# A change to a kernel

A Trainium2 kernel in raw Bass. Each change is traced through the code before it is run; then its result is given, and at the end why.

## The inputs

From the reference program:

~~~python
D_MODEL = 1024
BATCH = 1
SEQ = 1024
DEPTH = 2
DEC_BATCH = 8
DEC_SEQ = 1
PAST_LEN = 1024
PAGE_SIZE = 128
N_POOL_LAYERS = DEPTH // 2
N_ATTN_LAYERS = DEPTH - N_POOL_LAYERS
POOL_WINDOWS = (2, 4, 8, 16)
POOL_GROUP_W = D_MODEL // len(POOL_WINDOWS)
POOL_HIST = max(POOL_WINDOWS) - 1
D_FF = 2816
CONV_W = 3
ATTN_GROUPS = ((128, 1), (512, 4), (2048, 16))
N_GROUPS = len(ATTN_GROUPS)
HEADS_PER_GROUP = 8
HEAD_DIM = 64
ROT_DIM = HEAD_DIM // 4
ROPE_THETA = 500000.0
ATTN_BLOCK = 128
NORM_EPS = 1e-6
NEG_INF = -1e30
kernel_name = "yoco_pool_dilated_decoder_step"
_drawn_inputs = setup_inputs
def setup_inputs(seed: int = 0) -> dict:
    key = jax.random.key(seed)
    ks = jax.random.split(key, 22)
    f32 = jnp.float32
    def nrm(k, shape, s):
        return jax.random.normal(k, shape, f32) * s
    qkv_w = N_GROUPS * HEADS_PER_GROUP * HEAD_DIM
    out_w = HEADS_PER_GROUP * HEAD_DIM
    kv_shape = lambda win: (DEC_BATCH, min(win, PAST_LEN), 2, HEADS_PER_GROUP, HEAD_DIM)
    return {
        'x_prompt': nrm(ks[0], (BATCH, SEQ, D_MODEL), 1.0),
        'x_sample': nrm(ks[1], (DEC_BATCH, DEC_SEQ, D_MODEL), 1.0),
        'state_pool': nrm(ks[2], (N_POOL_LAYERS, DEC_BATCH, POOL_HIST, D_MODEL), 1.0),
        'state_conv': nrm(ks[3], (DEPTH, DEC_BATCH, CONV_W - 1, 2 * D_FF), 1.0),
        'cache_kv_w128': nrm(ks[4], kv_shape(ATTN_GROUPS[0][0]), 1.0),
        'cache_kv_w512': nrm(ks[5], kv_shape(ATTN_GROUPS[1][0]), 1.0),
        'cache_kv_w2048': nrm(ks[6], kv_shape(ATTN_GROUPS[2][0]), 1.0),
        'g_pool': 1.0 + nrm(ks[7], (N_POOL_LAYERS, D_MODEL), 0.05),
        'w_pool': nrm(ks[8], (N_POOL_LAYERS, len(POOL_WINDOWS), POOL_GROUP_W, POOL_GROUP_W), POOL_GROUP_W ** -0.5),
        'pool_scale': 1.0 + nrm(ks[9], (N_POOL_LAYERS, D_MODEL), 0.05),
        'g_ffn': 1.0 + nrm(ks[10], (DEPTH, D_MODEL), 0.05),
        'w_up': nrm(ks[11], (DEPTH, D_MODEL, 2 * D_FF), D_MODEL ** -0.5),
        'conv_w': nrm(ks[12], (DEPTH, CONV_W, 2 * D_FF), CONV_W ** -0.5),
        'conv_b': nrm(ks[13], (DEPTH, 2 * D_FF), 0.01),
        'w_down': nrm(ks[14], (DEPTH, D_FF, D_MODEL), D_FF ** -0.5),
        'g_kv': 1.0 + nrm(ks[15], (D_MODEL,), 0.05),
        'w_kv': nrm(ks[16], (D_MODEL, 2 * qkv_w), D_MODEL ** -0.5),
        'k_gain': 1.0 + nrm(ks[17], (HEAD_DIM,), 0.05),
        'g_attn': 1.0 + nrm(ks[18], (N_ATTN_LAYERS, D_MODEL), 0.05),
        'w_q': nrm(ks[19], (N_ATTN_LAYERS, D_MODEL, qkv_w), D_MODEL ** -0.5),
        'q_gain': 1.0 + nrm(ks[20], (N_ATTN_LAYERS, HEAD_DIM), 0.05),
        'w_o': nrm(ks[21], (N_ATTN_LAYERS, out_w, D_MODEL), out_w ** -0.5),
    }
def setup_inputs(seed=0):
    import zlib
    import numpy as np
    out = dict(_drawn_inputs(seed))
    spreads = {}
    factors = {'conv_b': 6.611, 'g_attn': 8.0, 'q_gain': 8.0}
    for name, (base, spread) in spreads.items():
        noise = np.random.default_rng([zlib.crc32(name.encode()), seed]).standard_normal(out[name].shape)
        drawn = base * np.exp(spread * noise) if base else spread * noise
        out[name] = jnp.asarray(drawn.astype(out[name].dtype))
    for name, factor in factors.items():
        out[name] = (out[name] * factor).astype(out[name].dtype)
    return out
~~~

## The kernel

This version passes the check below. Parts that the changes do not touch are left out, as marked.

~~~python
from contextlib import ExitStack
import numpy as np
import concourse.bass as bass
import concourse.mybir as mybir
P = 128
D = 1024
T = 1024
NS = 8
N = T + NS
NC = 3
NW = N // NC
HN = N // 2
HB = HN // 2
KH = D // P // 2
KC = D // P
F = 2816
NF = F // P
DW = 384
DEPTH = 2
# ... lines 20 to 25 stand in the diff
HEADS = 8
HD = 64
QW = HEADS * HD
DIL = (1, 4, 16)
HW = QW // 2
OW = QW + 2 * HEADS
SK = 129 + 129 + 65
XS = 32 + NS
EPS = 1e-6
NEG = -1e30
F32 = mybir.dt.float32
F32R = mybir.dt.float32r
# ... lines 38 to 42 left out
def build(nc, a, o):
    with ExitStack() as ctx:
        def sem(name):
            return ctx.enter_context(nc.semaphore(name))
        def sb(name, shape, dt=F32, scope=ctx):
            return scope.enter_context(nc.sbuf_tensor(name, shape, dt))
        ps = ctx.enter_context(nc.psum_tensor("ps", [P, 8, 512], F32))
# ... lines 50 to 58 left out
        w12 = sb("w12", [P, 2, 1024], F32R, rx)
        rx.close()
        sb("over_x", [P, KC, N])
        convh = sb("convh", [P, NF * 2, 32])
        rb = sb("rb", [P, N])
        acc = sb("acc", [P, N])
        sq = sb("sq", [P, 2, 16 + N])
        ident = sb("ident", [P, P])
        ones = sb("ones", [P, P])
        cwT = sb("cwT", [P, DEPTH * 3 * 2 * NF])
        cbT = sb("cbT", [P, DEPTH * 2 * NF])
        gT = sb("gT", [P, 6 * KC])
# ... lines 71 to 78 stand in the diff
        rx = ExitStack()
        stage = sb("stage", [P, 3, 1024], F32, rx)
        rx.close()
        rx = ExitStack()
        sb("over_s", [P, 2, 1024], F32, rx)
        w0a = sb("w0a", [P, 2, 512], F32R, rx)
        rx.close()
        sb("over_stage", [P, 3, 1024])
        r1 = ExitStack()
        xh = sb("xh", [P, KC, N], F32R, r1)
        xl = sb("xl", [P, KC, N], F32R, r1)
        r1.close()
# ... lines 91 to 220 left out
        srow = sq[0:NS, 1, 512:512 + QW]
        selS = samp[:, 0:4]
        sel8 = samp[0:64, 4:12]
        del8 = samp[0:64, 12:20]
        del64 = samp[0:NS, 20:84]
        diag = kc[:, 0, :]
        om1 = rb[:, 0:QW]
        om2 = acc[:, 0:QW]
        onew = rb[0:NS, QW:2 * QW]
        kvs = nc.dram_tensor("kvs", [GROUPS, N, 2, QW], F32, kind="Internal").ap()
        qs = nc.dram_tensor("qs", [GROUPS, N, QW], F32, kind="Internal").ap()
        gs = nc.dram_tensor("gs", [DEPTH, NF, P, N], F32, kind="Internal").ap()
# ... lines 233 to 238 stand in the diff
        x_dma = [sem(f"x_dma{i}") for i in range(4)]
        set0 = sem("set0")
        pro_pe = sem("pro_pe")
        pro_v = sem("pro_v")
        pro_a = sem("pro_a")
        vec = sem("vec")
        ssq = sem("ssq")
        rn = sem("rn")
        rn_a = sem("rn_a")
        scl = sem("scl")
        wp_in, wp_h, wp_l = sem("wp_in"), sem("wp_h"), sem("wp_l")
        tl_p, in_gb = sem("tl_p"), sem("in_gb")
        bd, ds_pe, ds_v, ds_h, ds_l = sem("bd"), sem("ds_pe"), sem("ds_v"), sem("ds_h"), sem("ds_l")
        dif_h, dif_l = sem("dif_h"), sem("dif_l")
        pool_pe, pool_x = sem("pool_pe"), sem("pool_x")
        out_w = sem("out_w")
        tl_out = sem("tl_out")
        split_sq, split_acc = sem("split_sq"), sem("split_acc")
        split_hi, split_lo = sem("split_hi"), sem("split_lo")
        xb_h, xb_l, xb_t, xb_m = (sem("xb_" + n) for n in ("h", "l", "t", "m"))
        x_in = sem("x_in")
        class Split:
            def __init__(self, sq, acc):
                self.sq = sq
# ... lines 263 to 278 stand in the diff
                self.kept = 32 * NF * L
                self.up_in = 32 * NF * L
                self.hi = self.lo = 4 * (NF - 1) * L
                self.s0 = 6 * L
                self.sum = 3 * NF * L
                self.pr = 7 * NF * L
                self.cp = 5 * NF * L
                self.cs = 2 * NF * L
                self.sums = self.ra = L
                self.r = 8 * L
                self.rc = 3 * L
# ... lines 290 to 297 stand in the diff
                self.fin = self.xa = 7 * KH * L
        f_up_in = [sem(f"f_up_in{i}") for i in range(2)]
        f_r, f_ct_pe, f_ct, f_ut, f_silu_ng, f_tap, f_hi, f_lo = (sem("f_" + n) for n in ("r", "ct_pe", "ct", "ut", "silu_ng", "tap", "hi", "lo"))
        f_s0h, f_s0l, f_sum, f_pr, f_cp, f_cs, f_rp, f_rc = (sem("f_" + n) for n in (
            "s0h", "s0l", "sum", "pr", "cp", "cs", "rp", "rc"))
        f_sums, f_ra = sem("f_sums"), sem("f_ra")
        f_a, f_b, f_conv, f_prod, f_kept = (sem("f_" + n) for n in ("a", "b", "conv", "prod", "kept"))
        sums_in = sem("sums_in")
        f_wd_in = [sem(f"f_wd_in{i}") for i in range(4)]
        f_dh, f_dl = sem("f_dh"), sem("f_dl")
        f_dn, f_fin, f_xa = sem("f_dn"), sem("f_fin"), sem("f_xa")
# ... lines 309 to 376 left out
        def high_done(L, b, k):
            return (xb_h, 7 * KH * L + SPLITS[L].index((b, k)) + 1)
        def low_done(L, b, k):
            return (xb_l, 7 * KH * L + SPLITS[L].index((b, k)) + 1)
        def sum_done(L, t, k):
            return (xb_t, 4 * KH * L + SUMS[L].index((t, k)) + 1)
# ... lines 383 to 411 left out
        def act_high(act, L, b, k):
# ... lines 413 to 416 left out
            if b[0] == "T":
# ... lines 418 to 420 left out
            nc.scalar.activation(blocks[b][0][:, k, :], src, ACT.Copy, scale=scale).then_inc(xb_h, 1)
        def act_scaled(act, L, k):
            act.wait_ge(*spilled(L, KH + k))
            act.wait_ge(split_sq, split[2 * L].sq + XORDER[L].index(KH + k) + 1)
            r = half(x[:, KH + k, :], 1)
            nc.scalar.activation(r, r, ACT.Copy, scale=xgain(L, KH + k)).then_inc(xb_m, 1)
# ... lines 427 to 460 left out
        def sp_start(sp):
            sp.dma_start(ident[:, :], a["ident"]).then_inc(in_id, 16)
# ... lines 463 to 482 left out
            for L in range(DEPTH):
                sp.dma_start(o["conv_sample"][L, :, 0, :], a["state_conv"][L, :, 1, :]).then_inc(out_w, 16)
# ... lines 485 to 488 left out
        def pe_start(pe):
            pe.wait_ge(in_id, 16)
            for g in range(16):
# ... lines 492 to 494 left out
                for i in range(4):
                    d = 4 * (g % 2) + i
                    mm = pe.transpose(ps[:, g % 8, i * P:(i + 1) * P], xin[:, g // 2, d * P:(d + 1) * P], ident[:, :])
# ... lines 498 to 500 left out
            for d in range(KC):
                mm = pe.transpose(ps[:, 0, d * NS:(d + 1) * NS], xsin[:, d * P:(d + 1) * P], ident[0:NS, 0:NS])
# ... lines 503 to 505 left out
            pe.transpose(ps[:, 1, 0:48], vC[:, :], ident[0:48, 0:48])
            pe.transpose(ps[:, 1, 48:136], vB[:, :], ident[0:88, 0:88])
            for i in range(3):
                mm = pe.transpose(ps[:, 1, 136 + 88 * i:224 + 88 * i], vA[:, i, :], ident[0:88, 0:88])
            mm.then_inc(pro_pe, 1)
            pe.wait_ge(in_ch, 16)
            for q in range(3):
                pe.wait_ge(*((pro_v, 7) if q == 1 else (pro_a, 6 + q // 2)))
                for i in range(CH * q, min(CH * (q + 1), 2 * NF)):
                    c = i - CH * q
                    mm = pe.transpose(ps[:, 3 + q, 32 * c:32 * c + 32], chin[:, i * P:(i + 1) * P], ident[0:32, 0:32])
                mm.then_inc(pro_pe, 1)
        def pro_copy(g):
# ... lines 519 to 521 left out
            if g == 16:
                return [(x[:, :, T:N], ps[:, 0, 0:KC * NS].rearrange("p (i n) -> p i n", i=KC))]
# ... lines 524 to 543 left out
        def dve_start(v):
# ... lines 545 to 573 left out
            def low(c):
# ... lines 575 to 577 left out
                nc.vector.scalar_tensor_tensor(
                    out=dl[:, c % 4, 0:T].rearrange("p (b n) -> p b n", b=2), in0=ps[:, b:b + 2, :],
                    scalar=gT[:, G_POOL + c:G_POOL + c + 1],
                    in1=dh[:, c % 4, 0:T].bitcast(F32).rearrange("p (b n) -> p b n", b=2), op0=ALU.mult,
                    op1=ALU.subtract).then_inc(dif_l, 1)
            def low_samples(c):
                v.wait_ge(ds_h, c + 1)
                nc.vector.tensor_tensor(dl[:, c % 4, T:N], hsum[:, c, :], dh[:, c % 4, T:N].bitcast(F32),
# ... lines 586 to 636 left out
        def act_start(act):
# ... lines 638 to 640 left out
            def turned(g, s):
                act.wait_ge(pro_pe, g + 1)
                for dst, src in pro_copy(g):
                    nc.scalar.activation(dst, src, ACT.Copy).then_inc(s, 1)
# ... lines 645 to 660 left out
            nc.scalar.activation(wh[:, 1:3, :], stage[:, 1:3, :], ACT.Copy).then_inc(wp_h, 1)
            def high(c):
# ... lines 663 to 665 left out
                nc.scalar.activation(dh[:, c % 4, 0:T].rearrange("p (b n) -> p b n", b=2), ps[:, b:b + 2, :], ACT.Copy,
                                     scale=gT[:, G_POOL + c:G_POOL + c + 1]).then_inc(dif_h, 1)
            def high_samples(c):
                act.wait_ge(ds_v, 2)
                nc.scalar.activation(dh[:, c % 4, T:N], hsum[:, c, :], ACT.Copy).then_inc(ds_h, 1)
# ... lines 671 to 777 left out
        def up_src(L, half_, part, f):
            w = a["w_up"][L].rearrange("(k p) n -> p k n", p=P)
            return w[:, KH * part:KH * part + KH, bass.ds(f * P + half_ * F, P)]
        def paired(L, i):
            return i == 6 or (L == 1 and i in (3, 5))
        def steps_before(L, i):
            return sum(NP - 2 if paired(L, j) else NP - 1 for j in range(i))
        def step_done(S, n):
            i, p = n // NP, n % NP
            if p < NP - 2 or (p == NP - 2 and not paired(S.L, i)):
# ... lines 788 to 809 left out
        AH, AL = slice(0, 512), slice(512, 1024)
# ... lines 811 to 814 left out
        def sp_down(sp, L, S, n):
            i, p = n // NP, n % NP
            name, slot = PRODUCTS[i], slot_of(n)
            w = a["w_down"][L]
            r0, r1_ = slice(p * P, (p + 1) * P), slice((NP + p) * P, (NP + p + 1) * P)
# ... lines 820 to 822 left out
            if name in ("P1", "P3", "P2"):
                xsrc = half(gs[L, p if name == "P1" else NP + p], 0 if name == "P3" else 1)
# ... lines 825 to 832 left out
            if i in (1, 3):
                sp.wait_ge(sums_in, summed(L, max(NP + p + 1, W_ROUND[p] + 3) if i == 1 else NP + p + 5))
# ... lines 835 to 842 left out
        def sp_ffn(sp, L, S, begin, done):
# ... lines 844 to 856 left out
            def keep(f):
                sp.wait_ge(f_prod, f + (S.prod + 1))
                sp.dma_start(gs[L, bass.ds(f, 1)].rearrange("o p n -> p (o n)"), cb[:, :]).then_inc(f_kept, 16)
                sp.wait_ge(f_silu_ng, 2 * f + (S.silu + 2))
                sp.dma_start(gneg[L, bass.ds(f, 1)].rearrange("o p n -> p (o n)"), gn[:, :]).then_inc(f_kept, 16)
# ... lines 862 to 875 left out
            with sp.Fori(1, NF - 2) as f:
# ... lines 877 to 880 left out
            keep(NF - 3)
            sp.wait_ge(f_pr, product_done(S, NF - 1, "P1"))
            for n in range(4):
                sp_down(sp, L, S, n)
            keep(NF - 2)
            for n in range(4, 8):
                sp_down(sp, L, S, n)
            sp_down(sp, L, S, 8)
            keep(NF - 1)
            backs = {NP * i + (4 if i == 1 else 2) + 2 * d: (i, d) for i in range(1, 4) for d in range(KH)}
            for n in range(9, NSTEPS):
# ... lines 892 to 897 stand in the diff
                    for d in range(4):
                        sp.wait_ge(*spilled(L, 4 + d))
                if n in (11, 12):
                    for d in range(2):
                        x_back(0, 2 * (n - 11) + d)
        def act_w0(act, S, part):
            out, src, ready = {"A11": (w0a[:, 0, :], stage[:, 0, AH], (f_up_in[0], S.up_in + 32)),
                               "s31": (w31[:, 0, :], rb[:, 0:1024], (f_sum, sums_of(S, 0, "s31"))),
                               "s2": (wa[:, 0, :], s0[:, :], (f_sum, sums_of(S, 0, "s2"))),
                               "A12": (w0x[:, 0, :], stage[:, 1, AH], (f_up_in[1], S.up_in + 32))}[part]
            act.wait_ge(*ready)
            nc.scalar.activation(out, src, ACT.Copy).then_inc(f_s0h, 1)
# ... lines 910 to 985 left out
        def act_copy_e1(act, S, f):
# ... lines 987 to 989 left out
            nc.scalar.activation(bank2(2), bank2(0), ACT.Copy).then_inc(f_cp, 1)
        def act_copy_u2(act, S, f):
# ... lines 992 to 994 left out
            nc.scalar.activation(cols2(half(acc, 0)), bank2(2), ACT.Copy).then_inc(f_cp, 1)
        def act_copy_c11(act, S, f):
            act.wait_ge(f_pr, product_done(S, f, "P2"))
            nc.scalar.activation(cols2(ua[:, 2:2 + HN]), bank2(0), ACT.Copy).then_inc(f_cp, 1)
        def act_copy_u3(act, S, f):
            act.wait_ge(f_pr, product_done(S, f, "P7"))
            nc.scalar.activation(cols2(half(acc, 1)), bank2(2), ACT.Copy).then_inc(f_cp, 1)
        def act_copy_c21(act, S, f):
# ... lines 1003 to 1005 left out
            nc.scalar.activation(cols2(ub[:, 2:2 + HN]), bank2(2), ACT.Copy, scale=-1.0).then_inc(f_cp, 1)
        def act_high_w(act, out, src, ready):
            act.wait_ge(*ready)
            nc.scalar.activation(out, src, ACT.Copy).then_inc(f_hi, 1)
        def act_blocks(act, S, Sx):
# ... lines 1011 to 1018 left out
            nc.scalar.activation(w0a[:, 0, :], stage[:, 1, AL], ACT.Copy).then_inc(f_s0h, 1)
# ... lines 1020 to 1027 left out
            nc.scalar.activation(w0x[:, 0, :], s0[:, :], ACT.Copy).then_inc(f_s0h, 1)
# ... lines 1029 to 1038 left out
            for i in range(2):
                nc.scalar.activation(rb[:, 512 * i:512 * i + 512], ps[:, 7 - i, :], ACT.Copy).then_inc(f_rc, 1)
# ... lines 1041 to 1044 left out
            nc.scalar.activation(rb[:, T:N], ps[:, 7, 0:NS], ACT.Copy).then_inc(f_rc, 1)
        def pe_product(pe, S, w_hi, w_lo, b, bank, first, pre=None):
            hi, lo = blocks[b]
            parts = []
            for k in range(KH):
                cols = slice(k * P, (k + 1) * P)
                parts += three(w_hi[:, cols], w_lo[:, cols], hi[:, k, :], lo[:, k, :])
# ... lines 1052 to 1058 left out
        def pe_ffn(pe, L, S, Sx, done):
# ... lines 1060 to 1067 left out
            for c in range(2):
                mm = pe.matmul(ps[:, 2 + c, 0:HB], ident[:, :], cwT[:, 0:HB], start=True, stop=True)
# ... lines 1070 to 1095 left out
            for i in range(8):
                mm = pe.matmul(ps[:, 7 - i // 4, i % 4 * P:(i % 4 + 1) * P], rtok[:, i:i + 1].to_broadcast([P, P]), ident[:, :],
# ... lines 1098 to 1108 left out
            pe.matmul(ps[:, 7, 0:NS], rtok[0:NS, 8:9].to_broadcast([NS, P]), ident[0:NS, 0:NS], start=True,
                      stop=True).then_inc(f_rp, 1)
            def body(f, last, tails):
# ... lines 1112 to 1115 left out
                pe.wait_ge(f_cp, copied(S, f, "e1"))
                pe_product(pe, S, w24[:, 0, AH], w24[:, 1, AH], "T2", 2, False)
                pe.wait_ge(f_lo, weights(S, f, "A12"))
                pe_product(pe, S, w12[:, 0, AH], w12[:, 1, AH], "B21", 0, False)
                pe_conv_tails(pe, S, tails[0])
                pe.wait_ge(f_cp, copied(S, f, "u2"))
                pe_product(pe, S, w31[:, 0, AH], w31[:, 1, AH], "T3", 2, False)
                if not last:
                    p1(f + 1)
                pe.wait_ge(f_cs, 2 * f + (S.cs + 1))
                pe_product(pe, S, w24[:, 0, AL], w24[:, 1, AL], "B22", 4, False)
                pe_conv_tails(pe, S, tails[1])
# ... lines 1128 to 1136 stand in the diff
                i, p, slot = n // NP, n % NP, slot_of(n)
                cols = slice(d * P, (d + 1) * P)
                for j, (w, m) in enumerate(three(dwh[slot][:, cols], dwl[slot][:, cols], dxh[slot], dxl[slot])):
                    for c in range(2):
                        mm = pe.matmul(ps[:, 2 * d + c, 0:HB], w, m[:, c * HB:(c + 1) * HB],
                                       start=(i in FRESH and p == 0 and j == 0), stop=(last and j == 2), skip_group_check=True)
                return mm
            def ready(n):
                pe.wait_ge(f_dl, S.dl + 2 * n + 2)
            def free(i, d):
                if i:
                    pe.wait_ge(f_xa, S.xa + KH * (i - 1) + d + 1)
                    if L == 1 and i in (4, 6):
                        result_copied(pe, RESULT_AT[i - 1], d)
                elif d < 2:
                    pe.wait_ge(f_cp, copied(S, NF - 1, "C21" if d else "C11"))
# ... lines 1153 to 1159 stand in the diff
                for d in range(KH):
                    if p == 0:
                        free(i, d)
                    mm = one(n, d, p == NP - 1)
                    if p == NP - 1:
                        mm.then_inc(f_fin, 1)
                if p < NP - 1:
                    mm.then_inc(f_dn, 1)
            def last_two(i):
                n = NP * i + NP - 2
                ready(n)
                ready(n + 1)
# ... lines 1172 to 1180 left out
            for d in range(3):
                free(0, d)
                one(0, d, False)
            ready(1)
            for d in range(3):
                one(1, d, False)
            pe_conv_tails(pe, S, TAILS[NF, 0])
            free(0, 3)
            one(0, 3, False).then_inc(f_dn, 1)
            one(1, 3, False).then_inc(f_dn, 1)
            for i in range(7):
                for p in range(2 if i == 0 else 0, NP - 2 if paired(L, i) else NP):
# ... lines 1193 to 1225 stand in the diff
            dve_s31(v, sq[:, 0, 0:1024])
        def dve_w_low31(v, S, f):
            dve_low_w(v, w31[:, 1, :], sq[:, 0, 0:1024], w31[:, 0, :], (f_hi, weights(S, f, "s31")), f_lo)
        def dve_w_s24(v, S, f):
            v.wait_ge(f_sum, sums_of(S, f, "s31"))
            nc.vector.tensor_tensor(sq[:, 1, 0:512], sq[:, 0, 512:1024], stage[:, 0, AH], ALU.add).then_inc(f_sum, 1)
            v.wait_ge(f_sum, sums_of(S, f, "s2"))
            nc.vector.tensor_tensor(sq[:, 1, 512:1024], sq[:, 1, 0:512], stage[:, 1, AH], ALU.add).then_inc(f_sum, 1)
        def dve_c22(v, S, f):
            v.wait_ge(f_cp, copied(S, f, "U3"))
            if not (isinstance(f, int) and f == 0):
                v.wait_ge(f_ut, 2 * f + S.ut)
# ... lines 1238 to 1249 left out
        def dve_tap(v, L, S, f, h, t):
            c, u = (cb, ub) if h else (ca, ua)
            own = 2 * h if t == 1 else 1 + 2 * h
            w = cwT[:, bass.ds(f + ((L * 3 + t) * 2 * NF + h * NF), 1)]
            if t == 1:
                v.wait_ge(f_tap, 2 * f + (S.tap + 1 + h))
            else:
                v.wait_ge(f_conv, 8 * f + (S.conv + own))
            nc.vector.scalar_tensor_tensor(out=c[:, 0:T], in0=u[:, t:t + T], scalar=w, in1=c[:, 0:T],
# ... lines 1259 to 1261 left out
            past = convh[:, bass.ds(f + h * NF, 1), L * 2 * NS + t:(L + 1) * 2 * NS:2].rearrange("p o s -> p (o s)")
            nc.vector.scalar_tensor_tensor(out=c[:, T:N], in0=past, scalar=w, in1=c[:, T:N],
# ... lines 1264 to 1268 left out
        def dve_ffn(v, L, S):
# ... lines 1270 to 1293 left out
            with v.Fori(2, NF - 1) as f:
# ... lines 1295 to 1306 left out
        def dve_down(v, S, n):
            i, slot = n // NP, slot_of(n)
# ... lines 1309 to 1319 left out
        def act_down(act, S, n):
            i, slot = n // NP, slot_of(n)
            act.wait_ge(f_wd_in[n % 4], S.wd_in[n % 4] + 32 * (n // 4) + 32)
            act.wait_ge(*((f_pr, product_done(S, NF - 1, "P5" if n < 4 else "P4")) if n < 8 else step_done(S, n - 4)))
            nc.scalar.activation(dwh[slot], dwr[slot], ACT.Copy).then_inc(f_dh, 1)
            nc.scalar.activation(dxh[slot], dxr[slot], ACT.Copy, scale=-1.0 if i == 1 else 1.0).then_inc(f_dh, 1)
# ... lines 1326 to 1334 left out
        T_LAGS = {0: 2, 1: 1, NP: 2, NP + 1: 1, NP + 4: 1, NP + 5: 1}
        def sums_begun(it):
            return 16 * (sum(n for lag, n in W_LAGS.items() if it - lag in W_ROUND) +
                         sum(n for lag, n in T_LAGS.items() if it - lag in range(NP)))
        def summed(L, it):
            return L * sum(sums_begun(k) for k in range(SUM_ROUNDS)) + sum(sums_begun(k) for k in range(it + 1))
        def pool_sums(q, L, S):
# ... lines 1342 to 1346 left out
            def blocks_of(p):
                return (w[p * P:(p + 1) * P, :], w[(NP + p) * P:(NP + p + 1) * P, :],
                        *(wsum[L, i, p * P:(p + 1) * P, :] for i in range(4)))
            for it in range(SUM_ROUNDS):
# ... lines 1351 to 1358 left out
                for lag in W_LAGS:
                    if it - lag not in W_ROUND:
                        continue
                    a1, a2, s1, s2, s3, s4 = blocks_of(W_ROUND.index(it - lag))
# ... lines 1363 to 1376 left out
                for lag in T_LAGS:
                    p = it - lag
                    if not 0 <= p < NP:
# ... lines 1380 to 1386 left out
                    elif lag == NP:
                        copy(t2, t1)
                        add(t3, half(gs[L, NP + p], 0))
                    elif lag == NP + 1:
                        add(t2, half(gs[L, NP + p], 0))
                    elif lag == NP + 4:
                        copy(t4, t2)
                    else:
                        add(t4, gneg[L, NP + p])
        def act_split_quad(act, S, Sx, i, d):
# ... lines 1397 to 1404 left out
            nc.scalar.activation(quadrant(xh, i, d), quadrant(x, i, d), ACT.Copy).then_inc(split_hi, 1)
# ... lines 1406 to 1421 left out
        def adds_after(S, i):
            return NP * (i + 1) + (1 if paired(S.L, i) else 2)
        def act_downs(act, S):
            for n in range(4, NSTEPS):
# ... lines 1426 to 1435 left out
        def split_quads_at(e, S, n, split_quad):
            for i in (3, 4, 5):
                d = n - NP * (i + 1) - 3
                if 0 <= d < KH:
                    split_quad(e, S, split[1], i, d)
        def dve_downs(v, S):
            for n in range(4, NSTEPS):
                dve_down(v, S, n)
                for i in range(6):
                    if n != adds_after(S, i):
                        continue
                    for d in range(KH):
                        add_x(v, S, i, d)
                        if S.L == 1 and i in RESULT_AT and d == 2:
                            copy_result(v, RESULT_AT[i], 1)
                    if S.L == 1 and i in RESULT_AT:
                        copy_result(v, RESULT_AT[i], 3)
# ... lines 1453 to 1459 stand in the diff
                    act.wait_ge(f_prod, f + S.prod)
                    act.wait_ge(f_kept, 32 * f + S.kept)
# ... lines 1462 to 1469 stand in the diff
            def negated(f, h):
                act.wait_ge(f_prod, f + (S.prod + 1))
                nc.scalar.activation(gn[:, :], half(cb, h), ACT.Copy, scale=-1.0).then_inc(f_silu_ng, 1)
            def body(f, last, tails, h=1):
# ... lines 1474 to 1481 stand in the diff
                act.wait_ge(f_conv, 8 * f + (S.conv - 2))
                act_copy_c11(act, S, f)
                silu(f - 1)
                if last:
                    act_down(act, S, 0)
                act_conv_tails(act, L, S, tails[0])
                act_copy_u3(act, S, f)
                if not last:
                    act_high_w(act, w31[:, 0, :], sq[:, 0, 0:1024], (f_sum, sums_of(S, f + 1, "s31")))
                    negated(f - 1, h)
                    act.wait_ge(f_pr, product_done(S, f, "P3"))
                    act_high_w(act, w24[:, 0, :], sq[:, 1, 0:1024], (f_sum, sums_of(S, f + 1, "s4")))
                else:
                    act_down(act, S, 1)
                    negated(f - 1, 1)
                    act_down(act, S, 2)
                    act_down(act, S, 3)
                act_conv_tails(act, L, S, tails[1])
# ... lines 1500 to 1513 stand in the diff
        RESULTS = ([[(1, (5, 6, 7))]], [[(1, (0, 1, 2, 3))], [(0, (0, 1, 2, 3))]], [[(0, (4, 5, 6, 7))], [(1, (4,))]])
        def result_cols(D1, d):
            return slice((KH * D1 + d) * P, (KH * D1 + d + 1) * P)
        def result_copies(r, d):
            out = []
            for c, parts in enumerate(RESULTS[r]):
                for D1, tiles in parts:
                    out.append((yst[:, tiles[0]:tiles[-1] + 1, result_cols(D1, d)],
                                ps[:, 2 * d + c, 0:len(tiles) * P].rearrange("p (i n) -> p i n", n=P)))
            if r != 1:
                out.append((yst[0:NS, 8, result_cols(1 if r == 0 else 0, d)], ps[0:NS, 2 * d + r // 2, 3 * P:4 * P]))
            return out
        def pe_result(pe, r, d):
            pe.wait_ge(f_xa, ffn[1].xa + KH * (3, 5, 6)[r] + d + 1)
            for c, parts in enumerate(RESULTS[r]):
                for D1, tiles in parts:
                    for k, t in enumerate(tiles):
                        mm = pe.transpose(ps[:, 2 * d + c, k * P:(k + 1) * P], x[:, KH * D1 + d, t * P:(t + 1) * P], ident[:, :])
            if r != 1:
                mm = pe.transpose(ps[0:NS, 2 * d + r // 2, 3 * P:4 * P], x[:, (KH if r == 0 else 0) + d, T:N], ident[:, :])
# ... lines 1534 to 1539 left out
        def copy_result(e, r, d):
            e.wait_ge(wo_y_pe, EARLY + KC + KH * r + d + 1)
            for dst, src in result_copies(r, d):
                if d % 2:
                    nc.vector.tensor_copy(dst, src).then_inc(y_v, 1)
                else:
                    nc.scalar.activation(dst, src, ACT.Copy).then_inc(y_a, 1)
        STORES = sum(2 * (len(p) + (r != 1)) for r, p in enumerate(RESULTS))
        def store_result(e, r, d):
            for i in (d - 1, d):
                result_copied(e, r, i)
            for parts in RESULTS[r]:
                for D1, tiles in parts:
                    cols = slice((KH * D1 + d - 1) * P, (KH * D1 + d + 1) * P)
                    e.dma_start(o["y_prompt"][0][tiles[0] * P:(tiles[-1] + 1) * P, cols].rearrange("(i p) n -> p i n", p=P),
                                yst[:, tiles[0]:tiles[-1] + 1, cols]).then_inc(y_out, 16)
            if r != 1:
                D1 = 1 if r == 0 else 0
                cols = slice((KH * D1 + d - 1) * P, (KH * D1 + d + 1) * P)
                e.dma_start(o["y_sample"][:, 0, cols], yst[0:NS, 8, cols]).then_inc(y_out, 16)
        MT = [P] * 8 + [NS]
        K0 = 5
        def pj_src(u, part, g, later):
# ... lines 1563 to 1566 left out
            return w[later:][bass.ds(g, 1), :, 2 * part:2 * part + 2, :].rearrange("o p k n -> p (o k) n")
        def sp_project(sp):
# ... lines 1569 to 1574 left out
            def body(g, last):
                for u in range(3):
                    for t in range(9):
                        G = 27 * g + 9 * u + t
                        M = MT[t]
# ... lines 1580 to 1585 left out
                        rows = slice(t * P, t * P + M)
                        dst = qs[bass.ds(g, 1), rows, :] if u == 1 else kvs[bass.ds(g, 1), rows, u // 2, :]
                        sp.dma_start(dst.rearrange("o p n -> (o p) n"), kn[0:M, t % 3, :]).then_inc(rows_out[t % 3], 16)
                        if last and u != 1:
                            kept = o["kv_w2048_prompt"][0, rows] if t < 8 else o["kv_w2048_sample"][:, 0]
# ... lines 1591 to 1597 left out
            for m, n in ((1, NSTEPS - 1), (0, NSTEPS), (2, NSTEPS)):
# ... lines 1599 to 1607 left out
            with sp.Fori(0, GROUPS - 1) as g:
# ... lines 1609 to 1615 left out
        def pj_piece(e, g, m, act):
# ... lines 1617 to 1622 left out
            for i in range(2):
# ... lines 1624 to 1632 left out
                if act:
                    ins = nc.scalar.activation(hi, w, ACT.Copy, scale=sc_)
# ... lines 1635 to 1642 left out
        def act_project(act):
# ... lines 1644 to 1647 left out
            def sample_low(g, u):
                act.wait_ge(pj_v, 27 * g + 9 * u + K0 + 8)
                nc.scalar.activation(srow, ps[32:XS, 2, :], ACT.Copy).then_inc(pj_k, 1)
            def body(g, last):
                for u in range(3):
                    for t in range(9):
                        for m in pieces_at(u, t, last):
                            pj_piece(act, g, m, True)
                        M, G = MT[t], 27 * g + 9 * u + t
# ... lines 1657 to 1671 left out
            with act.Fori(0, GROUPS - 1) as g:
                body(g, False)
            body(GROUPS - 1, True)
        def dve_project(v):
# ... lines 1676 to 1682 left out
            nc.vector.tensor_copy(xs[:, :, 0:NS], xh[:, :, T:N].bitcast(F32)).then_inc(pj_x, 1)
            v.wait_ge(split_lo, split[1].lo + 4 * KH)
            nc.vector.tensor_copy(xs[:, :, 32:XS], xl[:, :, T:N].bitcast(F32)).then_inc(pj_x, 1)
# ... lines 1686 to 1689 left out
            def body(g, last):
                for u in range(3):
                    for t in range(9):
# ... lines 1693 to 1696 left out
                        M, G = MT[t], 27 * g + 9 * u + t
# ... lines 1698 to 1724 left out
            with v.Fori(0, GROUPS - 1) as g:
                body(g, False)
            body(GROUPS - 1, True)
        def dve_masks(v):
            v.wait_ge(in_mask, 16)
            nc.vector.tensor_copy(identb[:, :], ident[:, :]).then_inc(at_mk, 1)
# ... lines 1731 to 1738 left out
        def pool_project(q):
# ... lines 1740 to 1742 left out
            with q.Fori(0, GROUPS) as g:
# ... lines 1744 to 1762 left out
        def pe_project(pe):
            def body(g, first, last=False):
                for u in range(3):
                    for t in range(9):
# ... lines 1767 to 1769 left out
                        M, G, tok = MT[t], 27 * g + 9 * u + t, slice(t * P, t * P + MT[t])
# ... lines 1771 to 1800 left out
            with pe.Fori(1, GROUPS - 1) as g:
# ... lines 1802 to 1807 left out
        def tile_rows(src, s):
            g, n, r, _ = STEPS[s]
            if g == 0:
                return [(slice(0, P), src[n * P:(n + 1) * P, :])]
            if g == 1:
                return [(slice(0, P), src.rearrange("(m r) c -> r m c", r=4)[r, n * P:(n + 1) * P, :])]
            v = src.rearrange("(u r) c -> r u c", r=16)
            return [(slice(64 * e, 64 * e + 64), v[2 * n + e]) for e in range(2)]
# ... lines 1816 to 1829 left out
        WIN = (128, 512, T)
        KV_PARTS = [(g, r, min(P, N - r), name) for g, name in enumerate(("kv_w128", "kv_w512"))
                    for r in range(T - WIN[g], N, P)]
# ... lines 1833 to 1842 left out
        def sp_attention(sp):
            sp.wait_ge(pj_pe, 27 * GROUPS)
            def load_q(s):
                if s >= 2:
                    sp.wait_ge(at_tp, 2 * s - 3)
                for part, src in tile_rows(qs[STEPS[s][0], 0:T], s):
                    sp.dma_start(qt[part, s % 2, :], src).then_inc(at_q[s % 2], 16)
            def load_kv(s):
                if s >= 5:
                    sp.wait_ge(at_o, 2 * s - 6 if STEPS[s - 4][3] else 2 * s - 8)
                for part, src in tile_rows(kvs[STEPS[s][0], 0:T].rearrange("t c n -> t (c n)"), s):
                    sp.dma_start(kvt[part, s % 5, :], src).then_inc(at_kv[s % 3], 16)
            def load_sample(n):
                s, g = n // 3, n % 3
                if g == 0:
                    if s >= 2:
                        sp.wait_ge(sm_p, n - 3)
                    sp.dma_start(qb[:, s % 2, :, :], qs[:, T + s, :].partition_broadcast(P)).then_inc(sm_q[s % 2], 16)
# ... lines 1861 to 1870 left out
            for g in range(GROUPS):
                sp.dma_start(qn[:, g, :], qs[g, T:N, :]).then_inc(in_new, 16)
                sp.dma_start(stage[0:NS, g, :], kvs[g, T:N].rearrange("t c n -> t (c n)")).then_inc(in_new, 16)
            sp.dma_start(samp[:, :], a["samp"]).then_inc(in_new, 16)
            for s in range(NSTEP + 3):
# ... lines 1876 to 1884 left out
                if 4 <= s < 4 + len(KV_PARTS):
                    g, first, rows, name = KV_PARTS[s - 4]
                    dst = (o[name + "_prompt"][0] if first < T else o[name + "_sample"][:, 0]).rearrange("t c h e -> t c (h e)")
                    at = first - (T - WIN[g]) if first < T else 0
                    sp.dma_start(dst[at:at + rows], kvs[g, first:first + rows]).then_inc(out_w, 16)
# ... lines 1890 to 1920 left out
        def pe_first_turns(pe):
            pe.wait_ge(at_q[0], moved(0, 2))
            for hp in range(4):
                mm = pe.transpose(ps[:, 7, hp * P:(hp + 1) * P], qt0[:, hp * P:(hp + 1) * P], ident[:, :])
            mm.then_inc(at_tp, 1)
            pe.wait_ge(at_kv[0], 16)
            for hp in range(4):
                mm = pe.transpose(ps[:, 6, hp * P:(hp + 1) * P], kvt0[:, hp * P:(hp + 1) * P], ident[:, :])
# ... lines 1929 to 1935 left out
        def pe_attention(pe):
            def turn(tile, s):
                for hp in range(4):
                    mm = pe.transpose(ps[:, 7, hp * P:(hp + 1) * P], tile[:, hp * P:(hp + 1) * P], ident[:, :])
# ... lines 1940 to 1948 left out
            def scores(i):
# ... lines 1950 to 1962 left out
                for pair in range(2):
                    for w, slot in enumerate(slots):
                        for odd in range(2):
                            part = slice(64 * odd, 64 * odd + 64)
# ... lines 1967 to 1972 left out
            def turn_p(i):
# ... lines 1974 to 1977 left out
                for n in range(8 if wide(i) else 4):
                    mm = pe.transpose(ps[:, 4 + n // 4, n % 4 * P:(n % 4 + 1) * P], prob[:, i % 2, n * P:(n + 1) * P],
                                      ident[:, :])
# ... lines 1981 to 2006 left out
            for i in range(NH + 2):
# ... lines 2008 to 2015 left out
                if i == H_SM:
# ... lines 2017 to 2019 left out
                    for g in range(GROUPS):
                        pe.transpose(ps[0:64, 5, g * P:g * P + KEYS[g]], sc[0:KEYS[g], g * 64:(g + 1) * 64],
                                     ident[0:KEYS[g], 0:KEYS[g]])
# ... lines 2023 to 2026 left out
                if i == H_SM + 2:
                    pe.wait_ge(sm_st, 3)
                    for g in range(GROUPS):
                        mm = pe.transpose(ps[0:KEYS[g], 5, g * 64:(g + 1) * 64], sall[:, g * P:g * P + KEYS[g]],
                                          ident[0:64, 0:64])
# ... lines 2032 to 2137 left out
        def act_attention(act):
            for i in range(NH + 2):
# ... lines 2140 to 2151 left out
                if 0 < i <= NH and wide(i - 1):
                    act.wait_ge(at_pt, i)
                    nc.scalar.activation(probT[:, (i - 1) % 2, 512:1024], ps[:, 5, :], ACT.Copy).then_inc(at_pb, 1)
# ... lines 2155 to 2189 left out
        def dve_merge(v):
# ... lines 2191 to 2236 left out
            def samples():
                v.wait_ge(sm_fh, 1)
                nc.vector.tensor_tensor(oTl[:, :, T:N], ps[:, 5, 0:4 * NS].rearrange("p (c s) -> p c s", c=4),
                                        oTh[:, :, T:N].bitcast(F32), ALU.subtract).then_inc(sm_fl, 1)
# ... lines 2241 to 2289 left out
        def act_merge(act):
# ... lines 2291 to 2294 left out
            def hi(t):
                act.wait_ge(mg_pe, t + 1)
                nc.scalar.activation(oTh[:, :, t * P:(t + 1) * P], ps[:, turn_bank(t), :].rearrange("p (c n) -> p c n", c=4),
                                     ACT.Copy).then_inc(mg_h, 1)
            def middle(t):
                act.wait_ge(mg_v, MG * t + 4)
                for h in range(HEADS):
                    row = om[:, t % 4, 1, h * HD:(h + 1) * HD]
                    ins = nc.scalar.activation(row, row, ACT.Copy, scale=ow[:, t % 2, 3, 8 + h:9 + h])
                ins.then_inc(mg_p, 1)
            def samples():
                act.wait_ge(sm_f, 1)
                nc.scalar.activation(oTh[:, :, T:N], ps[:, 5, 0:4 * NS].rearrange("p (c s) -> p c s", c=4),
                                     ACT.Copy).then_inc(sm_fh, 1)
            def split_wo(k):
                act.wait_ge(piece_in[k % 3], 64 * GROUPS + 16 * (k // 3 + 1))
                nc.scalar.activation(woh[:, k, :], stage[:, k % 3, :], ACT.Copy).then_inc(wo_h, 1)
# ... lines 2312 to 2350 left out
        def pe_merge(pe):
# ... lines 2352 to 2363 left out
            def turn(t):
# ... lines 2365 to 2368 left out
                for c in range(4):
                    cols = slice(c * P, (c + 1) * P)
                    out = ps[:, turn_bank(t), cols]
                    pe.matmul(out, ot[:, t % 2, 0, cols], ident[:, :], start=True, stop=False)
                    mm = pe.matmul(out, om[:, t % 4, 1, cols], ident[:, :], start=False, stop=True)
# ... lines 2374 to 2376 left out
            for t in range(8):
# ... lines 2378 to 2382 left out
                if t == 1:
                    pe.wait_ge(sm_st, 14)
                    for c in range(4):
                        cols = slice(c * P, (c + 1) * P)
                        for i, m in enumerate((om1, om2)):
                            out = ps[:, 5, c * NS + 4 * i:c * NS + 4 * i + 4]
                            pe.matmul(out, m[:, cols], selS, start=True, stop=False)
                            mm = pe.matmul(out, onew[:, cols], ident[0:NS, 4 * i:4 * i + 4], start=False, stop=True)
# ... lines 2391 to 2400 left out
        def _(sp):
            sp_start(sp)
            def begin0(e, n):
                if n == 1:
                    sp_pool_tails(e)
                    e.wait_ge(wp_l, 1)
                    e.wait_ge(wp_h, 1)
            sp_ffn(sp, 0, ffn[0], begin0, pool_x)
            sp_project(sp)
            sp_attention(sp)
            sp_merge(sp)
            def begin1(e, n):
                e.wait_ge(wo_h, 4)
                e.wait_ge(wo_l, 4)
# ... lines 2415 to 2422 stand in the diff
            pool_start(g)
            pool_sums(g, 0, ffn[0])
            pool_quads(g, split[1])
            pool_project(g)
            pool_attention(g)
            pool_split(g, split[2])
            pool_sums(g, 1, ffn[1])
        @block.scalar
        def _(act):
            act_start(act)
            act_ffn(act, 0, ffn[0])
# ... lines 2434 to 2481 left out
def constants():
    ident = np.eye(P, dtype=np.float32)
# ... lines 2484 to 2495 left out
    pos = np.minimum(np.arange(T + P), T).astype(np.float32)
# ... lines 2497 to 2517 left out
    return dict(ident=ident, sel=sel, sdiag=sdiag, band=band, rot=rot, masks=masks, samp=samp, diag=diag)
_OUTS = {
    "y_prompt": (1, T, D), "y_sample": (NS, 1, D), "pool_prompt": (1, 1, HIST, D), "pool_sample": (1, NS, HIST, D),
    "conv_prompt": (DEPTH, 1, 2, 2 * F), "conv_sample": (DEPTH, NS, 2, 2 * F),
    "kv_w128_prompt": (1, 128, 2, HEADS, HD), "kv_w128_sample": (NS, 1, 2, HEADS, HD),
    "kv_w512_prompt": (1, 512, 2, HEADS, HD), "kv_w512_sample": (NS, 1, 2, HEADS, HD),
    "kv_w2048_prompt": (1, T, 2, HEADS, HD), "kv_w2048_sample": (NS, 1, 2, HEADS, HD),
}
def kernel(**inputs):
# ... lines 2527 to 2530 left out
    a = {name[3:]: nc.dram_tensor(name, v.shape, mybir.dt.from_np(v.dtype), kind="ExternalInput").ap()
         for name, v in arrays.items()}
    o = {name: nc.dram_tensor("out_" + name, shape, F32, kind="ExternalOutput").ap() for name, shape in _OUTS.items()}
# ... lines 2534 to 2536 left out
~~~

## The check

Each version is built for the chip and then run in the instruction-level simulator with its race detector on. The run must end, and the outputs must be finite and agree with the reference within bounds. A version can fail by a data race, a semaphore race, a deadlock, NaN or inf, wrong values, a read of memory that it has not written, or a refusal by the build. The simulator fills memory that was never written with NaN and refuses most reads of bytes that still belong to an earlier tile. The race detector takes semaphore waits and drains, with what follows from them, as order. Queue order serves between TensorE's matmuls and transposes, except in the row-tile case below; on another engine it does not order a compute instruction's write after an earlier compute instruction's read, whatever the distance. It also counts as data races, when nothing orders them, two engines on one PSUM bank and 32-partition quadrant, reads included; two matmuls from different row tiles of one tiling mode into one bank and quadrant; and two Pool instructions in which different Q7 cores both read or both write the same 16 partitions, the cores being counted from each operand's start partition. A wait on an engine's compute instruction covers its earlier compute instructions. Most reads of SBUF or PSUM bytes last written under another tensor's name are refused, padding included.

## Change 1, to the kernel above

~~~diff
--- before.py
+++ after.py
@@ -20,6 +20,7 @@
 HIST = 15
 TAIL = HIST + NS
 CT = 2 + NS
+NP = NF // 2
 BW = 144
 WINDOWS = (2, 4, 8, 16)
 GROUPS = 3
@@ -71,8 +72,8 @@
         sel = sb("sel", [NS * HIST, 4, NS])
         sdiag = sb("sdiag", [NS, 4, NS])
         hsum = sb("hsum", [P, KC, NS])
-        utail = sb("utail", [P, 2 * NF, CT])
-        ctm = sb("ctm", [CT, 2, 512])
+        utail = sb("utail", [P, 4, CT, NP])
+        ctm = sb("ctm", [CT * NP, 4, P])
         rtok = sb("rtok", [P, 9])
         xs = sb("xs", [P, KC, XS], F32R)
         rtmp = sb("rtmp", [P, 4, 9])
@@ -233,6 +234,7 @@
         gneg = nc.dram_tensor("gneg", [DEPTH, NF, P, HN], F32, kind="Internal").ap()
         tsum = nc.dram_tensor("tsum", [DEPTH, 4, NF // 2, P, HN], F32, kind="Internal").ap()
         wsum = nc.dram_tensor("wsum", [DEPTH, 4, F // 2, 512], F32, kind="Internal").ap()
+        cts = nc.dram_tensor("cts", [DEPTH, 4, CT, NP, P], F32, kind="Internal").ap()
         xsp = nc.dram_tensor("xsp", [KC, P, N], F32, kind="Internal").ap()
         os_ = nc.dram_tensor("os_", [GROUPS, T, OW], F32, kind="Internal").ap()
         in_id, in_ph, in_xs, in_v, in_ch = (sem(n) for n in ("in_id", "in_ph", "in_xs", "in_v", "in_ch"))
@@ -263,16 +265,14 @@
                 self.acc = acc
                 self.hi = self.lo = 0
         PRODUCTS = ("P1", "P6", "P7", "P4", "P5", "P3", "P2")
-        NP = NF // 2
         NSTEPS = 7 * NP
         FRESH = (0, 4, 6)
         TARGETS = ((0, 1), (0, 0), (1, 0), (1, 1), (1, 0), (0, 0), (0, 1))
         QUADS = {3: 0, 4: 1, 5: 2, 6: 3}
         RESULT_AT = {3: 0, 5: 1, 6: 2}
-        ct_out = [sem(f"ct_out{i}") for i in range(2)]
+        ct_out, cv_out = sem("ct_out"), sem("cv_out")
         class Ffn:
             def __init__(self, L):
-                self.ct_out = [32 * 6 * L, 32 * 5 * L]
                 self.L = L
                 self.ab = self.prod = NF * L
                 self.conv = 8 * NF * L
@@ -290,8 +290,7 @@
                 self.ut = 2 * NF * L
                 self.tap = 2 * NF * L
                 self.silu = 2 * NF * L
-                self.ct_pe = NF // 2 * L
-                self.ct = NF // 2 * L
+                self.ct_pe = self.ct = 4 * L
                 self.wd_in = [32 * (c * L) for c in (20, 19, 19, 19)]
                 self.dh = self.dl = 2 * NSTEPS * L
                 self.dn = (7 * (NP - 1) - 1) * L
@@ -892,6 +891,8 @@
                 if n in backs:
                     x_back(*backs[n])
                 sp_down(sp, L, S, n)
+                if n == NSTEPS - 8:
+                    sp_conv_tails(sp, L)
                 if n == 11:
                     sp.wait_ge(f_kept, S.kept + 32 * NF)
                     sp.wait_ge(f_ut, S.ut + 2 * NF)
@@ -1128,9 +1129,9 @@
                 pe.wait_ge(f_cp, copied(S, f, "U3"))
                 pe_product(pe, S, w12[:, 0, AL], w12[:, 1, AL], "T4", 2, False)
             body(1, False, ((), ()))
-            with pe.Fori(2, NF - 3) as f:
+            with pe.Fori(2, NF - 2) as f:
                 body(f, False, ((), ()))
-            for f in range(NF - 3, NF):
+            for f in range(NF - 2, NF):
                 body(f, f == NF - 1, [TAILS.get((f, h), ()) for h in range(2)])
         def pe_down(pe, L, S):
             def one(n, d, last):
@@ -1153,7 +1154,7 @@
                 elif d == 2:
                     pe.wait_ge(f_cs, S.cs + 2 * NF)
                 else:
-                    pe.wait_ge(f_ct, S.ct + NF // 2)
+                    pe.wait_ge(f_ct, S.ct + 4)
             def step(n):
                 i, p = n // NP, n % NP
                 ready(n)
@@ -1193,33 +1194,34 @@
                     step(NP * i + p)
                 if paired(L, i):
                     last_two(i)
-        TAILS = {(NF - 3, 0): (0, 1), (NF - 3, 1): (2, 3), (NF - 2, 0): (6, 7), (NF - 2, 1): (8, 9), (NF - 1, 0): (4,),
-                 (NF, 0): (5, 10)}
+        TAILS = {(NF - 2, 0): (0,), (NF - 2, 1): (2,), (NF, 0): (1, 3)}
         TAIL_ORDER = [q for some in TAILS.values() for q in some]
         def kept_by(q):
-            return max(2 * (i % NF) + i // NF + 1 for i in range(4 * q, 4 * q + 4))
+            return max(2 * (i % NF) + i // NF + 1 for i in range(NP * q, NP * q + NP))
+        def tail_out(q):
+            i = TAIL_ORDER.index(q)
+            return ps[0:CT * NP, 6, i * P:(i + 1) * P]
         def pe_conv_tails(pe, S, some):
             for q in some:
-                i = TAIL_ORDER.index(q)
                 pe.wait_ge(f_ut, S.ut + kept_by(q))
-                if i >= 2:
-                    pe.wait_ge(f_ct, S.ct + i - 1)
-                for j in range(4):
-                    mm = pe.transpose(ps[0:CT, 6 + i % 2, j * P:(j + 1) * P], utail[:, 4 * q + j, :], ident[:, :])
-                mm.then_inc(f_ct_pe, 1)
+                pe.transpose(tail_out(q), utail[:, q, :, :].rearrange("p c j -> p (c j)"), ident[:, :]).then_inc(f_ct_pe, 1)
+        def sp_conv_tails(sp, L):
+            def rows(c0, c1):
+                return cts[L, :, c0:c1].rearrange("q c j n -> c q (j n)")
+            sp.wait_ge(ct_out, 16 * 4 * (L + 1))
+            sp.dma_start(o["conv_prompt"][L, 0].rearrange("c (q n) -> c q n", q=4), rows(0, 2)).then_inc(cv_out, 16)
+            sp.dma_start(o["conv_sample"][L, :, 1, :].rearrange("c (q n) -> c q n", q=4), rows(2, CT)).then_inc(cv_out, 16)
         def act_conv_tails(act, L, S, some):
             for q in some:
                 i = TAIL_ORDER.index(q)
                 act.wait_ge(f_ct_pe, S.ct_pe + i + 1)
-                if i >= 2 or L:
-                    act.wait_ge(ct_out[i % 2], S.ct_out[i % 2] + 32 * (i // 2))
-                nc.scalar.activation(ctm[:, i % 2, :], ps[0:CT, 6 + i % 2, :], ACT.Copy).then_inc(f_ct, 1)
+                if L:
+                    act.wait_ge(ct_out, 16 * 4)
+                nc.scalar.activation(ctm[:, q, :], tail_out(q), ACT.Copy).then_inc(f_ct, 1)
             for q in some:
                 i = TAIL_ORDER.index(q)
                 act.wait_ge(f_ct, S.ct + i + 1)
-                cols = slice(q * 512, (q + 1) * 512)
-                act.dma_start(o["conv_prompt"][L, 0][:, cols], ctm[0:2, i % 2, :]).then_inc(ct_out[i % 2], 16)
-                act.dma_start(o["conv_sample"][L, :, 1, cols], ctm[2:CT, i % 2, :]).then_inc(ct_out[i % 2], 16)
+                act.dma_start(cts[L, q].rearrange("c j n -> (c j) n"), ctm[:, q, :]).then_inc(ct_out, 16)
         def dve_w_s31(v, S, f):
             for i in range(2):
                 v.wait_ge(f_up_in[i], 32 * f + (S.up_in + 32))
@@ -1453,7 +1455,7 @@
                 if S.L == 0:
                     split_quads_at(v, S, n, dve_split_quad)
         def act_ffn(act, L, S):
-            def tap(f, h):
+            def tap(f, h, late):
                 c, u = (cb, ub) if h else (ca, ua)
                 act.wait_ge(f_b if h else f_a, f + (S.ab + 1))
                 if not (isinstance(f, int) and f == 0):
@@ -1462,8 +1464,8 @@
                 nc.scalar.activation(c[:, :], u[:, 2:2 + N], ACT.Identity,
                                      bias=cbT[:, bass.ds(f + (L * 2 * NF + h * NF), 1)],
                                      scale=cwT[:, bass.ds(f + ((L * 3 + 2) * 2 * NF + h * NF), 1)]).then_inc(f_tap, 1)
-                nc.scalar.activation(utail[:, bass.ds(f + h * NF, 1), :].rearrange("p o c -> p (o c)"), u[:, T:2 + N],
-                                     ACT.Copy).then_inc(f_ut, 1)
+                nc.scalar.activation(utail[:, 2 * h + late, :, bass.ds(f - NP * late, 1)].rearrange("p c o -> p (c o)"),
+                                     u[:, T:2 + N], ACT.Copy).then_inc(f_ut, 1)
             def silu(f):
                 act.wait_ge(f_conv, 8 * f + (S.conv + 6))
                 nc.scalar.activation(ca[:, :], ca[:, :], ACT.Silu).then_inc(f_silu_ng, 1)
@@ -1474,8 +1476,8 @@
                 act_copy_c21(act, S, f - 1)
                 act_copy_e1(act, S, f)
                 act_high_w(act, w12[:, 0, :], stage[:, 1, :], (f_up_in[1], 32 * f + (S.up_in + 32)))
-                tap(f - 1, 0)
-                tap(f - 1, 1)
+                tap(f - 1, 0, h)
+                tap(f - 1, 1, h)
                 act_copy_u2(act, S, f)
                 if not last:
                     act_high_w(act, wa[:, 0, :], stage[:, 0, AH], (f_up_in[0], 32 * f + (S.up_in + 64)))
@@ -1500,14 +1502,14 @@
             body(1, False, ((), ()), 0)
             with act.Fori(2, NP + 1) as f:
                 body(f, False, ((), ()), 0)
-            with act.Fori(NP + 1, NF - 3) as f:
+            with act.Fori(NP + 1, NF - 2) as f:
                 body(f, False, ((), ()))
-            for f in range(NF - 3, NF):
+            for f in range(NF - 2, NF):
                 body(f, f == NF - 1, [TAILS.get((f, h), ()) for h in range(2)])
             f = NF - 1
             act_copy_c21(act, S, f)
-            tap(f, 0)
-            tap(f, 1)
+            tap(f, 0, 1)
+            tap(f, 1, 1)
             act_conv_tails(act, L, S, TAILS[NF, 0])
             silu(f)
             negated(f, 1)
@@ -2415,8 +2417,7 @@
             sp_ffn(sp, 1, ffn[1], begin1, wo_x)
             sp.wait_ge(out_w, 16 * (3 + len(KV_PARTS)))
             sp.wait_ge(tl_out, 32)
-            sp.wait_ge(ct_out[0], 32 * 6 * DEPTH)
-            sp.wait_ge(ct_out[1], 32 * 5 * DEPTH)
+            sp.wait_ge(cv_out, 32 * DEPTH)
             sp.wait_ge(y_out, 16 * STORES)
         @block.gpsimd
         def _(g):
~~~

### Trace

1. The hunks, in order.
- `NP = NF // 2` = 11 moves to the top of the file.
- `utail` goes from [P, 44, 10] to [P, 4, 10, 11]. `ctm` goes from [10, 2, 512] to [110, 4, 128].
- New DRAM tensor `cts` [2, 4, 10, 11, 128].
- `ct_out` becomes one semaphore and `cv_out` is new. `S.ct_out` goes.
- `ct_pe = ct = 4 * L`.
- `sp_conv_tails` is called at n = NSTEPS − 8 = 69.
- The PE loop runs to NF − 2 = 20, and f = 20, 21 are unrolled.
- `free(0, 3)` waits `f_ct >= S.ct + 4`.
- New `TAILS`, `kept_by` and `tail_out` (bank 6 only). One transpose per q, and the wait `f_ct >= S.ct + i - 1` is removed. ScalarE copies and DMAs to `cts`, and SP copies `cts` to the outputs.
- `tap` gains `late` and a new `utail` index. The ScalarE loop bounds follow PE's.
- The final SP wait becomes `cv_out >= 64`.

2. Space. `utail` is 440 floats per partition before and after. `ctm` drops from 4096 to 2048 bytes. Nothing grows.

3. The `utail` index. `body(f, ..., h)` calls `tap(f - 1, ·, h)`. For f = 1..11, h = 0, the taps are 0..10 and go to slot 2h+0, column 0..10. For f = 12..21, h = 1, the taps are 11..20 and go to column 0..9. The closing `tap(21, ·, 1)` fills column 10. So q = 0, 1 are half 0 and q = 2, 3 are half 1, and all 44 columns are written. The output `rearrange("p c o -> p (c o)")` is 10 elements of step 11 in SBUF, fp32, which is legal for ScalarE.

4. Layout. The transpose input `p (c j)` is [128, 110] contiguous and the output is [110, 128] in PSUM, starting at partition 0. `cts[L, q]` as `(c j) n` matches the rows of `ctm[:, q, :]`. `rows` gives `c q (j n)` with 11·128 = 1408 = 5632/4 per q. The output column is q·1408 + j·128 + n, equal to (h·22 + f)·128 + n. The values land where the old `q * 512` slices put them.

5. `kept_by`. `f_ut` counts two per f. q=0: i = 0..10, max 21. q=2: i = 22..32, 2·10+1+1 = 22. q=1: i = 11..21, 43. q=3: 44. Each value is the count after the last tap of that group, so every transpose follows its `utail` writes.

6. Counts. `TAIL_ORDER` = [0, 2, 1, 3]: four `f_ct_pe`, four `f_ct` and four DMAs of 16 on `ct_out` per layer, matching `4 * L` and `16 * 4 * (L + 1)`. `TAILS.get((21, h), ())` is empty for both h. `cv_out` receives 2·16 per layer, 64 in all. `free(0, 3)` waits for all four copies before `one(0, 3)` writes banks 6 and 7.

7. Can the waits on `ct_out` be met by mixed increments? SP waits for 64 at n = 69 of layer 0, and ScalarE waits for 64 before its first layer-1 copy. The layer-1 DMAs are issued by ScalarE after its own wait for 64, so 64 is reached by the four layer-0 DMAs alone. SP's layer-0 wait precedes the rest of SP's stream, on which layer 1 depends. The wait for 128 is the full total. This suspicion closes. The same ScalarE wait orders the reuse of `ctm` after the layer-0 DMA reads, and `cts` is indexed by L.

8. Bank 6. Before the change, tail i used bank `6 + i % 2`, and PE waited `f_ct >= S.ct + i - 1`, the copy of tail i−2, the previous user of that bank. Now all four tails share bank 6, partitions 0..109 (all four quadrants), at columns i·128, and PE waits for no copy. The Trainium skill, "PSUM — Partial Sum Buffer", states that two engines on one bank and quadrant collide even at different addresses, so disjoint columns do not help. Does another wait order the transpose of tail i+1 against ScalarE's copy of tail i?

9. Tail 0 (q=0) against tail 1 (q=2), body f = 20. ScalarE copies columns 0..127 in `act_conv_tails(tails[0])` and then runs `act_copy_u3(act, S, 20)`. On PE, between `pe_conv_tails(tails[0])` and `pe_conv_tails(tails[1])`, the waits are `copied(S, 20, "u2")`, those inside `p1(21)` (left out), and `f_cs >= 2f + S.cs + 1`. `act_copy_u2` is issued before the tail copy, so it does not cover it. `pe.wait_ge(f_cp, copied(S, f, "U3"))` stands after `tails[1]`, too late. `f_ut >= 22` was met long before. The increments of `f_cs` and the body of `p1` are left out, so whether they follow U3 of f = 20 cannot be told. This pair stays open.

10. Tail 1 against tail 2. ScalarE copies tail 1 at the end of body 20. PE then waits `copied(S, 21, "e1")` in body 21, a later ScalarE instruction, which covers the earlier copy. The transpose of tail 2 in `pe_down` comes after that wait and is ordered.

11. Tails 2 and 3 (q=1, q=3), `TAILS[NF, 0]`. PE runs:
- wait `f_ut >= 43`, transpose to columns 256..383, `f_ct_pe` becomes 3;
- wait `f_ut >= 44`, transpose to columns 384..511, `f_ct_pe` becomes 4.

ScalarE runs `tap(21, 0, 1)`, `tap(21, 1, 1)`, then waits `f_ct_pe >= S.ct_pe + 3` and reads `tail_out(1)` in bank 6. That wait names the first transpose only. The second transpose waits on `f_ut >= 44`, raised by a ScalarE instruction issued before this copy, so it says nothing about the copy. No line stands between the two transposes apart from that wait. The copy of columns 256..383 and the PE write of columns 384..511 have no order in either direction, and both touch bank 6 on partitions 0..109. In the old code the pair (5, 10) had i = 9 and 10, banks 7 and 6, which kept them apart. This is a bank conflict as the check defines it, fully visible in the printed lines, in both layers.

12. Remaining places. Transposes into one bank clear written-bits only, and each overwrites its own columns, so earlier tails keep their data. Could SP hang at n = 69? The ScalarE DMAs are issued at the end of `act_ffn` and depend on the transposes near the start of `pe_down`, which need only down steps 0 and 1, loaded by SP before n = 9. There is no cycle. The DRAM-to-DRAM copies move contiguous 1408-element runs from SP with no cast. `conv_sample[L, :, 1, :]` is disjoint from the row 0 written in `sp_start`. The waits that order layer-1 taps after the layer-0 transposes are not in the changed lines, and the pattern of that reuse is unchanged.

13. Weighing. Shapes, indices, counts and layout all agree, and no build refusal or deadlock shows. The unordered pair on bank 6 in step 11 does not depend on the schedule, because between two engines the detector counts only waits and drains, with what follows from them, and it is met at the end of layer 0's up phase. The open pair of step 9 would be met earlier and is of the same kind. The forecast is a data race: a PSUM bank conflict between TensorE's transpose of q=3 and ScalarE's copy of q=1.

Verdict before the run: it fails with a data race (chance of passing: 7 in 100).

### Result

The version failed with a data race.

~~~text
PsumBankConflict: PSUM bank conflict (core 0): Activation READ(ps) and the earlier PE WRITE(ps) both use PSUM bank 6, partitions 0-31, and nothing orders them: the earlier instruction is PE instruction #4172 and engine Activation is only synchronized with PE instructions through #4171.
Prior Instruction I-7089 :  PE Matmult wait:S[f_ut]>=44 out=[dt.float32@ps_set+3456:[[4096, 110], [1, 128]]] in=[dt.float32@ident_set:[[128, 128], [1, 128]], dt.float32@utail_set+330:[[440, 128], [1, 110]]] start_tensor_calc=True stop_tensor_calc=True is_transpose=True tile_size=(128, 128) tile_position=(0, 0)  update:S[f_ct_pe]++1
Current Instruction I-3258 : ACT Activation wait:S[f_ct_pe]>=3 out=[dt.float32@ctm_set+128:[[512, 110], [1, 128]]] in=[dt.float32@ps_set+3328:[[4096, 110], [1, 128]], 0, 1, 0] func=ActivationFunctionType.Copy  update:S[f_ct]++1
~~~

## Trying a fix

Step 11 found it. ps_set+3456 (6·512+384) and utail_set+330 are PE's transpose of q=3; ps_set+3328 and ctm_set+128 are ScalarE's copy of q=1, synchronized only through #4171. Removing PE's f_ct wait exposed this; the restored wait also closes step 9's pair.

~~~diff
--- before.py
+++ after.py
@@ -1204,5 +1204,8 @@
         def pe_conv_tails(pe, S, some):
             for q in some:
+                i = TAIL_ORDER.index(q)
                 pe.wait_ge(f_ut, S.ut + kept_by(q))
+                if i:
+                    pe.wait_ge(f_ct, S.ct + i)
                 pe.transpose(tail_out(q), utail[:, q, :, :].rearrange("p c j -> p (c j)"), ident[:, :]).then_inc(f_ct_pe, 1)
         def sp_conv_tails(sp, L):
~~~

Tail i now starts after the copy of tail i-1, so bank 6 has one user at a time. ScalarE copies q=1 on f_ct_pe 3 before it asks for 4, so no cycle appears there. In body 20 the original kernel waited for same-body copies at this place. Counts and space stay the same. The remaining risk is a fault hidden later, in the DRAM route or layer 1; the trace found none. Chance of passing: 88 in 100.

The patched version passed the check.

The run confirms that the added wait cures the fault in the simulator; the patched version was not run on a chip. "Removing PE's f_ct wait exposed this" is wrong for the reported pair, and "restored" is not exact: even if it had been kept, the old wait, `S.ct + i - 1`, would not have held tail 3 for the copy of tail 2; the patch waits for `S.ct + i`.

## Why change 1 failed

The Trainium skill, "PSUM — Partial Sum Buffer", states the rule: two engines that access one bank and quadrant at once collide even at disjoint columns. By that page, when the two overlap on a chip, the hardware raises `PSUM_COLLISION` and the read may return wrong data (not run).

Before the change, two things together protected these lines. The bank `6 + i % 2` kept neighbouring tails apart, and the wait on `f_ct` held a transpose for the copy of tail i−2 in the same bank. The change set off the fault by moving all tails into one bank, where the copy of tail i−1 has to be waited for too. The patch keeps the one bank and supplies that order.

The trace in hindsight. The forecast was right, and for the right cause. Step 11 decided it and holds. Step 9 rested on left-out lines (`p1` and the increments of `f_cs`) and stayed open. The run stopped at the later pair, so the pair q=0, q=2 was likely ordered by those lines; the patched version orders the pair itself. Step 10 rested partly on the definition of `copied`, which is left out, and step 12 on left-out lines for the loads in `sp_down`. Step 12 is also wrong on one point: only the DMAs of q=1 and q=3 are issued at the end of `act_ffn`; those of q=0 and q=2 are issued in body 20, after transposes in that body. Its conclusion does not change. The patched version keeps those lines, `kept_by`, the `cts` layout and the counts, and it passed the check with them. It does not test step 10, because it makes tail 2 wait for the copy of tail 1; the failing run got past the transpose of tail 2 without reporting that pair.

To carry over. When a change packs several TensorE outputs into different columns of one PSUM bank, check that each of these writes and each ScalarE or VectorE access to that bank and quadrant are ordered, one way or the other, by waits or drains and what follows from them. A wait by the reader on its own producer does not order it against the next write.
